# A change to a kernel

A Trainium2 kernel in raw Bass. Each change is traced through the code before it is run; then its result is given, and at the end why.

## The inputs

From the reference program:

~~~python
D_MODEL = 1024
BATCH = 1
SEQ = 1024
DEPTH = 2
A_HEADS = 8
A_HEAD_DIM = 64
A_WIDTH = A_HEADS * A_HEAD_DIM
IDX_HEADS = 8
IDX_DIM = 64
TOPK_MAX = 256
Q_BLOCK = 128
REL_BUCKETS = 32
REL_MAX_DIST = 128
B_HEADS = 4
B_KEY_DIM = 64
B_VAL_DIM = 128
B_KEY_WIDTH = B_HEADS * B_KEY_DIM
B_VAL_WIDTH = B_HEADS * B_VAL_DIM
GATE_RANK = 16
GATE_NORMALIZER = 16.0
GLA_CHUNK = 64
LRU_WIDTH = D_MODEL
LRU_BLOCKS = 4
LRU_BLOCK_DIM = LRU_WIDTH // LRU_BLOCKS
CONV_WIDTH = 4
LRU_C = 8.0
EPS = 1e-6
N_EVEN = (DEPTH + 1) // 2
N_ODD = DEPTH // 2
EVEN_SPLIT_SIZES = (
    A_WIDTH, A_WIDTH, A_WIDTH, A_WIDTH,
    IDX_HEADS * IDX_DIM, IDX_DIM, IDX_HEADS,
    B_KEY_WIDTH, B_KEY_WIDTH, B_VAL_WIDTH,
    B_VAL_WIDTH, GATE_RANK,
)
EVEN_IN = sum(EVEN_SPLIT_SIZES)
MIX_WIDTH_EVEN = A_WIDTH + B_VAL_WIDTH
kernel_name = "hybrid_dsa_gla_rglru_sandwich"
_drawn_inputs = setup_inputs
def setup_inputs(seed: int = 0) -> dict:
    key = jax.random.key(seed)
    ks = jax.random.split(key, 20)
    f32 = jnp.float32
    def nrm(k, shape, scale):
        return jax.random.normal(k, shape, f32) * scale
    u = jax.random.uniform(ks[16], (N_ODD, LRU_WIDTH), f32, 0.9, 0.999)
    a0 = u ** (1.0 / LRU_C)
    return {
        'x': nrm(ks[0], (BATCH, SEQ, D_MODEL), 1.0),
        'rel_bias': nrm(ks[1], (REL_BUCKETS, A_HEADS), 0.2),
        'pre_norm': 1.0 + nrm(ks[2], (DEPTH, D_MODEL), 0.05),
        'post_norm': 1.0 + nrm(ks[3], (DEPTH, D_MODEL), 0.05),
        'even_w_in': nrm(ks[4], (N_EVEN, D_MODEL, EVEN_IN), D_MODEL ** -0.5),
        'even_gate_w2': nrm(ks[5], (N_EVEN, GATE_RANK, B_KEY_WIDTH), GATE_RANK ** -0.5),
        'even_gate_b2': nrm(ks[6], (N_EVEN, B_KEY_WIDTH), 0.1),
        'even_w_out': nrm(ks[7], (N_EVEN, MIX_WIDTH_EVEN, D_MODEL), MIX_WIDTH_EVEN ** -0.5),
        'odd_w_in': nrm(ks[8], (N_ODD, D_MODEL, 2 * LRU_WIDTH), D_MODEL ** -0.5),
        'odd_conv_w': nrm(ks[9], (N_ODD, CONV_WIDTH, LRU_WIDTH), CONV_WIDTH ** -0.5),
        'odd_conv_b': nrm(ks[10], (N_ODD, LRU_WIDTH), 0.02),
        'odd_w_a': nrm(ks[11], (N_ODD, LRU_BLOCKS, LRU_BLOCK_DIM, LRU_BLOCK_DIM), LRU_BLOCK_DIM ** -0.5),
        'odd_b_a': nrm(ks[12], (N_ODD, LRU_WIDTH), 0.02),
        'odd_w_x': nrm(ks[13], (N_ODD, LRU_BLOCKS, LRU_BLOCK_DIM, LRU_BLOCK_DIM), LRU_BLOCK_DIM ** -0.5),
        'odd_b_x': nrm(ks[14], (N_ODD, LRU_WIDTH), 0.02),
        'odd_lambda': jnp.log(a0) - jnp.log1p(-a0),
        'odd_w_out': nrm(ks[15], (N_ODD, LRU_WIDTH, D_MODEL), LRU_WIDTH ** -0.5),
    }
def setup_inputs(seed=0):
    import zlib
    import numpy as np
    out = dict(_drawn_inputs(seed))
    spreads = {}
    factors = {'rel_bias': 3.087, 'odd_b_a': 22.387, 'odd_b_x': 8.0}
    for name, (base, spread) in spreads.items():
        noise = np.random.default_rng([zlib.crc32(name.encode()), seed]).standard_normal(out[name].shape)
        drawn = base * np.exp(spread * noise) if base else spread * noise
        out[name] = __import__('jax').numpy.asarray(drawn.astype(out[name].dtype))
    for name, factor in factors.items():
        out[name] = (out[name] * factor).astype(out[name].dtype)
    return out
~~~

## The kernel

This version passes the check below. Parts that the changes do not touch are left out, as marked.

~~~python
from contextlib import ExitStack, contextmanager
from itertools import zip_longest
import numpy as np
import concourse.bass as bass
from concourse import mybir
F32 = mybir.dt.float32
F32R = mybir.dt.float32r
BF16 = mybir.dt.bfloat16
I32 = mybir.dt.int32
ALU = mybir.AluOpType
ACT = mybir.ActivationFunctionType
P = 128
T = 1024
D = 1024
NT = T // P
KD = D // P
HALF = 512
A_HEADS, A_DIM = 8, 64
PAIRS = A_HEADS // 2
TOPK = 256
B_HEADS, B_KEY, B_VAL = 4, 64, 128
# ... lines 22 to 29 left out
NEG = -3.0e38
# ... lines 31 to 36 left out
BITS = 31
LOGIT_SCALE = (A_DIM ** -0.5, 1.0)
# ... lines 39 to 42 left out
        self.sem, self.n = sem, 0
# ... lines 44 to 56 left out
def build(nc, x, rel_bias, pre_norm, post_norm, even_w_in, even_gate_w2, gate_b2, even_w_out,
          odd_w_in, odd_channels, odd_w_a, odd_w_x, odd_w_out, near_buckets, out):
    ctx = ExitStack()
    KB = 1024
    BASE = 16512
    R0, R1, R2, R3 = BASE, BASE + 64 * KB, BASE + 128 * KB, BASE + 168 * KB
    R4 = R3 + 39424
    def at(name, shape, dt, offset):
        return nc.alloc_sbuf_tensor_at(name, shape, dt, offset=offset)
    def dram(name, shape):
        return nc.dram_tensor(name, shape, F32).ap()
    def sem(name):
        return ctx.enter_context(nc.semaphore(name))
# ... lines 70 to 105 left out
    v = at("v", [P, NT, A_HEADS * A_DIM], F32, R3 + (o1 + 3 * P) * 4 + 4 * KB)
    def score_of(qb):
        return score[:, sc_off[qb]:sc_off[qb] + (qb + 1) * P]
    def mask_of(qb):
        return score_of(qb) if qb in QBS else low_mask[:, qb * P:(2 * qb + 1) * P]
# ... lines 111 to 116 stand in the diff
    rej = at("rej", [P, 6], I32, SM + 32)
    cnt = at("cnt", [P, 6], F32, SM + 64)
    need = at("need", [P, 6], F32, SM + 96)
    eqt = at("eqt", [P, T], BF16, R1 + 60 * KB)
    rank = at("rank", [P, T], F32, R1 + 56 * KB)
    junk1 = at("junk1", [P, 3, T], BF16, R1 + 56 * KB)
    kdec = at("kdec", [P, 2, T], F32, R1 + 48 * KB)
    g_a = at("g_a", [P, T], F32, R1 + 36 * KB)
# ... lines 125 to 127 left out
    kn = at("kn", [P, 2, 2, P], F32, R1 + 44 * KB)
    g_d = at("g_d", [P, T], F32, R1 + 32 * KB)
    gjunk = at("gjunk", [P, B_HEADS, B_VAL], BF16, R2 + 19 * KB)
# ... lines 131 to 133 left out
    att = at("att", [P, 2, B_HEADS, P], F32, R2 + 32 * KB)
    state = at("state", [P, 4, 2, B_VAL], F32, R2 + 36 * KB)
    g_st = at("g_st", [P, 2, B_HEADS * B_VAL], F32, R1 + 32 * KB)
    qkH = [at("qkH0", [P, 2, T], F32R, R1 + 16 * KB), at("qkH1", [P, 2, T], F32R, R2 + 16 * KB)]
    qkL = [at("qkL0", [P, 2, T], F32R, R1 + 24 * KB), at("qkL1", [P, 2, T], F32R, R2 + 32 * KB)]
    prob = at("prob", [P, 4, T], F32, R1 + 36 * KB)
# ... lines 140 to 149 stand in the diff
    xt1 = at("xt1", [P, 2, D], F32, R3)
    tmp1 = at("tmp1", [P, 2, D], F32, R3 + 8 * KB)
# ... lines 152 to 155 left out
    h1H = at("h1H", [P, KD, T], F32R, R1 + 16 * KB)
    h1L = [at("h1L0", [P, KD // 2, T], F32R, R1), at("h1L1", [P, KD // 2, T], F32R, R1 + 48 * KB)]
# ... lines 158 to 171 left out
    w2_at += [(R1 + 8 * i * KB, R1 + (8 * i + 4) * KB) for i in range(KD - 3)]
# ... lines 173 to 177 left out
    junk3 = at("junk3", [P, D], BF16, R3 + 29 * KB)
    ident = at("ident", [P, P], F32, R4)
# ... lines 180 to 186 stand in the diff
    odd_par = small[:, 68:132]
    conv_w = small[:, 68:100].rearrange("p (c j) -> p c j", j=4)
    conv_b, bias_a, bias_x = small[:, 100:108], small[:, 108:116], small[:, 116:124]
    lam, lam_e, lam_p, lam_n = (small[:, 124 + 8 * n:132 + 8 * n] for n in range(4))
    lam_z = small[:, 164:172]
    ps = ctx.enter_context(nc.psum_tensor("ps", [P, 8, HALF], F32))
    bias_d = dram("bias_d", [A_HEADS, P, 3 * P])
    gate_d = dram("gate_d", [KD, P, T])
    gla_d = dram("gla_d", [T, B_HEADS * B_VAL])
# ... lines 196 to 200 left out
    C_AV, C_BV, C_BQK, C_AG, C_BG, C_PAIR, C_WOE, C_ODD, C_WOO = 4, 8, 12, 16, 20, 24, 32, 40, 56
# ... lines 202 to 217 left out
    def copy_count(*key):
        return sum(k[0] not in BY_DVE for k in PRODUCTS[:nth_product(*key) + 1])
# ... lines 220 to 252 left out
    gate_out = [sem("gate_out0"), sem("gate_out1")]
    w2_in = sem("w2_in")
# ... lines 255 to 260 stand in the diff
    near_ready = sem("near_ready")
# ... lines 262 to 268 stand in the diff
    b_turned, b_gated = sem("b_turned"), sem("b_gated")
    row_in, units_begun = sem("row_in"), sem("units_begun")
# ... lines 271 to 273 left out
    par_in, lam_1, lam_3 = sem("par_in"), sem("lam_1"), sem("lam_3")
# ... lines 275 to 279 left out
        sem(n) for n in ("gate_full", "gate_sig", "decay_done", "tanh_done", "ratio_done", "mult_done", "y_done"))
    x2_in, o2_out = [sem("x2_in0"), sem("x2_in1")], [sem("o2_out0"), sem("o2_out1")]
    ys_hi, ys_lo, mix2_full, post2_rms, post2_done, x2_ready = (sem(n) for n in ("ys_hi", "ys_lo", "mix2_full", "post2_rms", "post2_done", "x2_ready"))
    dve_step, act_step, pool_step, pe_step = sem("dve_step"), sem("act_step"), sem("pool_step"), sem("pe_step")
# ... lines 284 to 300 left out
    NW = PAIRS * NT
    BLOCKS, blocks_of = [], []
    for n in range(NW):
# ... lines 304 to 309 left out
        return 2 * e + n % 2
    def column_of(n, e):
# ... lines 312 to 320 stand in the diff
        FILLERS.append(parts[:count])
        for p, f, part in parts[:count]:
            ended[p, f] = a
        parts = parts[count:]
# ... lines 325 to 328 left out
    def _(sp):
# ... lines 330 to 368 left out
        sp.dma_start(ikH[64:P, :].bitcast(F32), ikH[0:64, :].bitcast(F32)).then_inc(ik_twice, 16)
        sp.dma_start(ikL[64:P, :].bitcast(F32), ikL[0:64, :].bitcast(F32)).then_inc(ik_twice, 16)
# ... lines 371 to 388 stand in the diff
                    sp.wait_ge(near_ready, 2 * ((p - 2) * NT + NT - 1) + e + 1)
                sp.dma_start(near[:, p % 2 * 2 + e, :], bass.AP(tensor=bias_d.tensor, offset=(2 * p + e) * P * 3 * P + P - 1,
# ... lines 391 to 434 stand in the diff
        load_b_gate(0)
# ... lines 436 to 438 left out
        for i in range(2):
            sp.dma_start(g_back[i][:, :, :], gla_d[i * HALF:(i + 1) * HALF, :].rearrange("(t p) n -> p t n", p=P)).then_inc(g_back_in[i], 16)
# ... lines 441 to 443 left out
        load_a_gate(3)
# ... lines 445 to 450 left out
        sp.wait_ge(out_done, NW)
# ... lines 452 to 494 left out
    def _(pool):
        def low(c):
            pool.wait_ge(w_hi, c + 1)
            if C_WOE <= c < C_ODD:
                k = c - C_WOE
                pool.tensor_tensor(woL[:, k, :], raw_row[:, c % 2, :], woH[:, k, :].bitcast(F32), ALU.subtract).then_inc(w_lo, 1)
            elif c >= C_WOO:
                k = c - C_WOO
                pool.tensor_tensor(w2oL[k][:, :], raw_row[:, c % 2, :], w2oH[k][:, :].bitcast(F32), ALU.subtract).then_inc(w_lo, 1)
            elif c >= C_ODD:
                s = (c - C_ODD) % 3
                pool.tensor_tensor(w_slot_L[s][:, :, :], raw[:, c % 2, :, :], w_slot_H[s][:, :, :].bitcast(F32), ALU.subtract).then_inc(w_lo, 1)
            else:
                s = dst_slot(c)
                pool.tensor_tensor(wL[:, s, :, :], raw[:, c % 2, :, :], wH[:, s, :, :].bitcast(F32), ALU.subtract).then_inc(w_lo, 1)
        pool.memset(ident[:, :], 0.0).then_inc(pool_step, 1)
        pool.memset(epst, EPS).then_inc(const_done, 1)
# ... lines 512 to 552 left out
        for c in range(C_BQK + 2, C_AG + 2):
            low(c)
# ... lines 555 to 571 stand in the diff
            pool.wait_ge(near_in[p % 2 * 2 + e], 16 * (p // 2 + 1))
# ... lines 573 to 586 left out
        for a in range(NW + 2):
            if a < NW:
# ... lines 589 to 598 stand in the diff
                        low(C_PAIR + 2 * p + j)
            if 25 <= a < 33:
                low(C_WOE + a - 25)
        low(C_ODD)
        low(C_ODD + 1)
# ... lines 604 to 621 left out
    def _(act):
        def high(c):
            act.wait_ge(raw_in[c % 2], 16 * (c // 2 + 1))
            if C_WOE <= c < C_ODD or c >= C_WOO:
                k = c - (C_WOE if c < C_ODD else C_WOO)
                if c < C_ODD:
                    act.wait_ge(proj_full, len(PRODUCTS))
                    act.activation(woH[:, k, :], raw_row[:, c % 2, :], ACT.Copy).then_inc(w_hi, 1)
                else:
# ... lines 631 to 633 left out
                    act.activation(w2oH[k][:, :], raw_row[:, c % 2, :], ACT.Copy).then_inc(w_hi, 1)
                return
            if c >= C_ODD:
# ... lines 637 to 641 left out
                act.activation(w_slot_H[i % 3][:, :, :], raw[:, c % 2, :, :], ACT.Copy).then_inc(w_hi, 1)
# ... lines 643 to 645 left out
            act.activation(wH[:, dst_slot(c), :, :], raw[:, c % 2, :, :], ACT.Copy).then_inc(w_hi, 1)
        steps = Tally(act_step)
        def own(ins):
            steps(ins)
            act.wait_ge(act_step, steps.n)
        def square(t, tile, ss, junk):
            own(act.activation(junk[:, :], tile, ACT.Square, accum_out=ss[:, t:t + 1]))
        def root(t, ss, done):
            act.activation(rms[:, t:t + 1], ss[:, t:t + 1], ACT.Sqrt, bias=epst, scale=1.0 / D).then_inc(done, 1)
# ... lines 655 to 662 left out
        def high_h(t):
            act.wait_ge(h_turned, t + 1)
            b = S_BANK[t % 2]
            act.activation(hH[:, :, t * P:(t + 1) * P], ps[:, b:b + 2, :].rearrange("p b (k n) -> p (b k) n", n=P),
                           ACT.Copy).then_inc(hh_done, 1)
        def high_mixed():
            act.wait_ge(mixed_in, 32)
            act.wait_ge(mixed_pad, 2)
            act.activation(mxH[:, :, :], rawm[:, :, :], ACT.Copy).then_inc(mixed_hi, 1)
        def high_first(q):
            c, hf = FIRST[q]
            cols = slice(hf * HALF, (hf + 1) * HALF)
            act.wait_ge(proj_full, q + 1)
            if c < C_AV:
                act.wait_ge(h_ready, c + 1)
                act.activation(iqH[:, c, cols], ps[:, q % 2, :], ACT.Copy).then_inc(proj_high, 1)
            else:
                act.activation(iwblr[0:A_HEADS, cols], ps[64:64 + A_HEADS, q % 2, :], ACT.Copy)
                act.activation(iwblr[IW_BLR_AT:IW_BLR_AT + RANK, cols], ps[IW_BLR_AT:IW_BLR_AT + RANK, q % 2, :], ACT.Copy)
                act.activation(ikH[0:64, cols], ps[0:64, q % 2, :], ACT.Copy).then_inc(proj_high, 1)
# ... lines 683 to 706 left out
        for q in range(3, 2 * N_IQ):
            high_first(q)
            if q == 3:
                act.wait_ge(bias_sum, 1)
                act.activation(brow[:, :], ps[0:A_HEADS, 7, 0:3 * P], ACT.Copy).then_inc(bias_row, 1)
                act.wait_ge(bias_row, 1)
                act.dma_start(bias_d, brow[:, :].unsqueeze(1).to_broadcast([A_HEADS, P, 3 * P])).then_inc(bias_out, 16)
# ... lines 714 to 727 left out
        def values_out(name, s, t):
# ... lines 729 to 731 left out
            act.activation(dst[:, t, s * NEAR:(s + 1) * NEAR], ps[:, q % 2, 0:NEAR], ACT.Copy).then_inc(proj_copied, 1)
# ... lines 733 to 752 left out
        for pr, g_l, g_n in ((0, g_a, g_b), (1, kdec[:, 1, :], g_b1)):
            for hf in range(2):
                q = nth_product("gate", pr, hf)
                act.wait_ge(proj_full, q + 1)
                act.activation(g_l[:, hf * HALF:(hf + 1) * HALF], ps[:, q % 2, :], ACT.Identity, bias=b2[:, pr:pr + 1]).then_inc(proj_copied, 1)
            act.wait_ge(proj_copied, copy_count("gate", pr, 1))
            own(act.activation(g_n[:, :], g_l[:, :], ACT.Abs))
            own(act.activation(g_n[:, :], g_n[:, :], ACT.Exp, scale=-1.0))
            act.activation(g_n[:, :], g_n[:, :], ACT.Ln, bias=onet).then_inc(ln_ready, 1)
        def exponents(pr):
# ... lines 763 to 765 left out
            act.activation(g_a[:, :], g_c[:, :], ACT.Exp, scale=1.0 / 16).then_inc(exp_ready, 1)
            act.activation(g_b[:, :], g_c[:, :], ACT.Exp, scale=-1.0 / 16).then_inc(exp_ready, 1)
            act.wait_ge(cum_ready, 2 * pr + 2)
            act.activation(g_d[:, :], g_d[:, :], ACT.Exp, scale=-1.0 / 16).then_inc(exp_ready, 1)
        for n, i in enumerate(BQK_ORDER):
            for hf in range(2):
                q = nth_product("bqk", i, hf)
                act.wait_ge(proj_full, q + 1)
                act.activation(bqk[:, i, hf * HALF:(hf + 1) * HALF], ps[:, q % 2, :], ACT.Copy).then_inc(proj_copied, 1)
# ... lines 775 to 777 left out
        def keys_out(t):
# ... lines 779 to 781 left out
            act.activation(kn[:, t % 2, :, :], ps[:, 2, 0:2 * P].rearrange("p (a n) -> p a n", a=2), ACT.Copy).then_inc(kn_ready, 1)
        def gla_result(u):
            act.wait_ge(o_full, u + 1)
            b = 4 + u % 2
            if u:
                act.wait_ge(o_out, u)
            if u >= 2:
                act.wait_ge(gla_out[u % 2], 16 * (u // 2))
            act.activation(g_st[:, u % 2, :], ps[:, b, :], ACT.Copy)
            for h in range(B_HEADS):
# ... lines 792 to 807 stand in the diff
                if i == gla_at(t)[0]:
                    keys_out(t)
# ... lines 810 to 815 stand in the diff
            if p >= 2:
                for e in range(2):
                    act.wait_ge(s_full[e], NT * (p - 1))
            act.activation(qkH[p % 2][:, j, hf * HALF:(hf + 1) * HALF], ps[:, PAIR_BANK(p, f), :], ACT.Copy,
                           scale=LOGIT_SCALE[j]).then_inc(proj_high, 1)
        def exponent(n, e):
            i, c, w = buffer_of(n, e), column_of(n, e), (n % NT + 1) * P
            act.wait_ge(max_ready[e], n + 1)
            act.activation(prob[:, i, 0:w], prob[:, i, 0:w], ACT.Exp, bias=nmx[:, c:c + 1],
                           accum_out=lsum[:, c:c + 1]).then_inc(exp_done[e], 1)
        def copy_turned(g, e):
# ... lines 827 to 833 left out
            act.activation(pT[:, e, 0:m * P], ps[:, TURN_BANK[e], 0:m * P], ACT.Copy).then_inc(turn_out, 1)
        for f in range(2):
            split_pair(0, f)
        for a in range(NW + 2):
# ... lines 838 to 843 left out
                        copy_turned(g, e)
# ... lines 845 to 860 stand in the diff
                high(C_WOE + a - 25)
        act.wait_ge(b_turned, len(B_PIECES))
# ... lines 863 to 865 left out
        act.wait_ge(b_gated, len(B_PIECES))
        def split_mix(t):
            if t >= 2:
                act.wait_ge(mix_full, t - 1)
            act.activation(msH[:, t % 2, :, :], mixT[:, :, t * P:(t + 1) * P], ACT.Copy).then_inc(ms_hi, 1)
        split_mix(0)
        split_mix(1)
        for t in range(NT + 1):
# ... lines 874 to 883 left out
            if t:
                u = t - 1
                act.wait_ge(h1_turned, u + 1)
                act.activation(h1H[:, :, u * P:(u + 1) * P], ps[:, 6:8, :].rearrange("p b (k n) -> p (b k) n", n=P),
                               ACT.Copy).then_inc(h1h_done, 1)
        act.wait_ge(xr_pad, 1)
        def xr_of(n, j, hf):
# ... lines 891 to 894 left out
            act.activation(xr[:, j, 3 + hf * HALF:3 + (hf + 1) * HALF], ps[:, ODD_BANK[i % 4], :], ACT.Copy).then_inc(xr_ready, 1)
        def xch_of(n, j):
# ... lines 897 to 899 left out
            act.activation(xcH[:, j, :], xc[:, j, :], ACT.Copy).then_inc(xch_done, 1)
        def gate_weights(n):
# ... lines 902 to 904 left out
            act.activation(gwH[:, :, :, :], gw_raw[:, :, :, :], ACT.Copy).then_inc(gw_hi, 1)
        def silu_of(n, j):
            if n:
                act.wait_ge(y_done, 2 * (n - 1) + j + 1)
            for hf in range(2):
                i = odd_half(n, 2 + j, hf)
                act.wait_ge(odd_full, i + 1)
                act.activation(silu_g[:, j, hf * HALF:(hf + 1) * HALF], ps[:, ODD_BANK[i % 4], :], ACT.Sigmoid).then_inc(sgg_done, 1)
        def sigmoids(n):
            if n:
                act.wait_ge(y_done, 2 * n)
            for j in range(2):
                for g, dst, bias in ((0, t_r, bias_a), (1, t_i, bias_x)):
                    act.wait_ge(gate_full, 4 * n + 2 * j + g + 1)
                    b = S_BANK[g]
                    act.activation(dst[:, j, :].rearrange("p (b w) -> p b w", b=2), ps[:, b:b + 2, :], ACT.Sigmoid,
                                   bias=bias[:, 2 * n + j:2 * n + j + 1]).then_inc(gate_sig, 1)
        def decays(n):
            act.wait_ge(gate_sig, 4 * n + 4)
            for j in range(2):
                J = 2 * n + j
                act.activation(t_a[:, j, :], t_r[:, j, :], ACT.Exp, scale=lam_n[:, J:J + 1])
                act.activation(y[:, J, :], t_r[:, j, :], ACT.Tanh, scale=lam_p[:, J:J + 1]).then_inc(tanh_done, 1)
        def roots(n):
            for j in range(2):
                act.wait_ge(ratio_done, 2 * n + j + 1)
                act.activation(t_r[:, j, :], y[:, 2 * n + j, :], ACT.Sqrt).then_inc(mult_done, 1)
        def split_y(k):
# ... lines 933 to 937 left out
            act.activation(ysH[k][:, :], y[:, k, :], ACT.Copy).then_inc(ys_hi, 1)
# ... lines 939 to 991 left out
    def _(dve):
        steps = Tally(dve_step)
        def own(ins):
            steps(ins)
            dve.wait_ge(dve_step, steps.n)
# ... lines 997 to 1009 left out
        def low_first(q):
            c, hf = FIRST[q]
            cols = slice(hf * HALF, (hf + 1) * HALF)
            dve.wait_ge(proj_high, q + 1)
            if c < C_AV:
                dve.wait_ge(h_ready, c + 5)
                dve.tensor_tensor(iqL[:, c, cols], ps[:, q % 2, :], iqH[:, c, cols].bitcast(F32), ALU.subtract).then_inc(proj_free, 1)
            else:
                dve.tensor_tensor(ikL[0:64, cols], ps[0:64, q % 2, :], ikH[0:64, cols].bitcast(F32), ALU.subtract).then_inc(proj_free, 1)
# ... lines 1019 to 1046 left out
        cand_f = cand[:, :].bitcast(F32)
        def count(qb, threshold, op, dst):
# ... lines 1049 to 1056 stand in the diff
                                             ALU.bitwise_xor, ALU.bitwise_xor))
            else:
                own(dve.tensor_tensor(cand[:, cols], cand[:, cols], rej[:, cols], ALU.bitwise_xor))
        def gates_summed(pr):
# ... lines 1061 to 1066 left out
            last = gc[:, :, CHUNK - 1:CHUNK].to_broadcast([P, NCH, CHUNK])
            dve.tensor_tensor(g_d[:, :].rearrange("p (c n) -> p c n", n=CHUNK), gc, last, ALU.subtract).then_inc(cum_ready, 1)
        def keys_decayed(pr):
            dve.wait_ge(exp_ready, 3 * pr + 1)
            dve.wait_ge(proj_copied, copy_count("bqk", 2 + pr, 1))
            dve.tensor_copy(decay[:, pr, :], g_a[:, CHUNK - 1:T:CHUNK])
            dve.scalar_tensor_tensor(bqk[:, pr, :], bqk[:, pr, :], B_KEY ** -0.5, g_a[:, :], ALU.mult, ALU.mult)
            dve.wait_ge(exp_ready, 3 * pr + 2)
# ... lines 1075 to 1084 stand in the diff
            if t >= 2:
                dve.wait_ge(o_full, t - 1)
            dve.copy_predicated(att[:, t % 2, :, :], tri[:, :].unsqueeze(1).to_broadcast([P, B_HEADS, P]),
                                ps[:, 3, :].rearrange("p (h n) -> p h n", h=B_HEADS)).then_inc(att_ready, 1)
            for c in (2 * t, 2 * t + 1):
# ... lines 1090 to 1096 left out
                for pr in range(2):
                    for e in range(2):
                        rows = slice(64 * e, 64 * e + 64)
                        ins = dve.scalar_tensor_tensor(state[rows, (c + 1) % 4, pr, :], state[rows, c % 4, pr, :],
                                                       decay[rows, pr, c:c + 1],
                                                       ps[rows, 6 + c % 2, pr * 2 * B_VAL + e * B_VAL:pr * 2 * B_VAL + (e + 1) * B_VAL],
                                                       ALU.mult, ALU.add)
                ins.then_inc(st_ready, 1)
        def beside(n):
# ... lines 1106 to 1111 left out
            if n == 32:
                keys_decayed(1)
# ... lines 1114 to 1121 stand in the diff
            dve.wait_ge(dve_step, steps.n)
        own(dve.tensor_scalar(rej[:, :], cnt[:, :], float(TOPK), -1.0, ALU.is_lt, ALU.mult))
        own(dve.tensor_scalar(cand[:, :], rej[:, :], 1 << 30, None, ALU.bitwise_xor))
        for g in range(2):
            for qb in GROUPS[g]:
# ... lines 1127 to 1141 stand in the diff
            dve.wait_ge(dve_step, steps.n)
        own(dve.tensor_scalar(need[:, :], cnt[:, :], -1.0, float(TOPK), ALU.mult, ALU.add))
        def make_mask(qb):
# ... lines 1145 to 1147 left out
            own(dve.tensor_tensor_scan(rank[:, 0:w], onet.to_broadcast([P, w]), eqt[:, 0:w], 0.0, ALU.mult, ALU.add))
# ... lines 1149 to 1167 left out
        def low_pair_result(p, f):
            hf, j = divmod(f, 2)
            cols = slice(hf * HALF, (hf + 1) * HALF)
# ... lines 1171 to 1173 left out
        def masked(n, e):
            i, c, qb = buffer_of(n, e), column_of(n, e), n % NT
            w = (qb + 1) * P
            banks, wb = pieces(w)
            b = S_BANK[e]
            dve.wait_ge(s_full[e], n + 1)
            dve.wait_ge(near_ready, 2 * n + e + 1)
            if n >= 2:
                dve.wait_ge(turn_full, 2 * blocks_of[n - 2][-1] + e + 1)
            dve.tensor_tensor_reduce(out=prob[:, i, 0:w].rearrange("p (b w) -> p b w", b=banks),
                                     in0=ps[:, b:b + banks, 0:wb],
                                     in1=mask_of(qb).rearrange("p (b w) -> p b w", b=banks),
                                     scale=1.0, scalar=NEG, op0=ALU.add, op1=ALU.max,
                                     accum_out=mx[:, c:c + 1]).then_inc(s_masked[e], 1)
            dve.wait_ge(s_masked[e], n + 1)
            dve.tensor_scalar(nmx[:, c:c + 1], mx[:, c:c + 1], -1.0, None, ALU.mult).then_inc(max_ready[e], 1)
        def inverses(n):
# ... lines 1191 to 1200 stand in the diff
        def gate_a(p, cols):
            dve.wait_ge(a_gate_in, 16 * (p + 1))
            dve.wait_ge(out_done, p * NT + cols.stop // P)
            return dve.tensor_tensor(mixT[:, p, cols], mixT[:, p, cols], a_gate[:, cols], ALU.mult)
        def gate_b(i):
            j, hf = B_PIECES[i]
            cols = slice(hf * HALF, (hf + 1) * HALF)
            dve.wait_ge(b_gate_in[j], 16)
            dve.wait_ge(b_turned, i + 1)
            dve.tensor_tensor(mixT[:, KD // 2 + j, cols], ps[:, 0, :], mixT[:, KD // 2 + j, cols], ALU.mult).then_inc(b_gated, 1)
        for f in range(2):
            low_pair_result(0, f)
        for a in range(NW + 3):
# ... lines 1214 to 1242 stand in the diff
        dve.wait_ge(row_in, 32)
        def after(t, b, weight, full_rms, xt, tmp, x_in_sems, posts, xs, wait_out=None):
            dve.wait_ge(full_rms, t + 1)
            own(dve.reciprocal(rstd[:, t:t + 1], rms[:, t:t + 1]))
            if wait_out is not None:
# ... lines 1248 to 1252 left out
            dst = xt if wait_out is None else tmp
# ... lines 1254 to 1296 left out
        def silu_half(n, j, hf):
            i = odd_half(n, 2 + j, hf)
            cols = slice(hf * HALF, (hf + 1) * HALF)
            dve.wait_ge(sgg_done, evictions(i)[1])
            dve.tensor_tensor(silu_g[:, j, cols], ps[:, ODD_BANK[i % 4], :], silu_g[:, j, cols], ALU.mult).then_inc(silu_g_done, 1)
# ... lines 1302 to 1340 left out
        for hf in range(2):
# ... lines 1342 to 1348 left out
        for hf in range(2):
# ... lines 1350 to 1360 left out
    def _(pe):
        steps = Tally(pe_step)
        def own(ins):
            steps(ins)
            pe.wait_ge(pe_step, steps.n)
# ... lines 1366 to 1370 left out
        def weights_first(bank, weights, hf, xs=(lambda k: hH[:, k, :], lambda k: hL[:, k, :]), ks=range(KD)):
            cols = slice(hf * HALF, (hf + 1) * HALF)
# ... lines 1373 to 1375 left out
        def bank_free(q):
# ... lines 1377 to 1379 left out
            else:
                pe.wait_ge(proj_copied, copy_count(*key))
# ... lines 1382 to 1432 left out
        def head_product(e, b, w, q, k):
# ... lines 1434 to 1436 left out
            for i in range(banks):
                cols = slice(i * wb, (i + 1) * wb)
# ... lines 1439 to 1509 left out
        def gla_output(u):
            pe.wait_ge(att_ready, u + 1)
            pe.wait_ge(st_ready, 2 * u + 1)
            if u >= 2:
                pe.wait_ge(o_out, u - 1)
            for h in (0, 2, 1, 3):
                cols = slice(h * B_VAL, (h + 1) * B_VAL)
# ... lines 1517 to 1534 left out
        def pair_part(p, f, part):
            hf, j = divmod(f, 2)
            if part == 0:
                pe.wait_ge(w_lo, C_PAIR + 2 * p + j + 1)
                if (p, f) == (0, 0):
                    pe.wait_ge(proj_copied, copy_count("g", C_PAIR - 1, 1))
                elif (p, f) == (0, 1):
                    pe.wait_ge(st_ready, NCH - 2)
                else:
                    pe.wait_ge(proj_free, low_count("pair", p, f) - 1)
            last = weights_first(PAIR_BANK(p, f), (wH[:, j], wL[:, j]), hf, ks=range(2 * part, 2 * part + 2))
            if part == 3:
                last.then_inc(proj_full, 1)
# ... lines 1548 to 1559 left out
        def turn(g):
            n, first, m = BLOCKS[g]
            for e in range(2):
                if first == 0:
                    pe.wait_ge(exp_done[e], n + 1)
                if g:
                    pe.wait_ge(turn_out, 2 * (g - 1) + e + 1)
                for i in range(m):
                    last = pe.transpose(ps[:, TURN_BANK[e], i * P:(i + 1) * P],
# ... lines 1569 to 1581 stand in the diff
            pe.wait_ge(turn_out, 2 * g + 2)
            for i in range(m):
                kb = first + i
                both = [pe.matmul(ps[e * A_DIM:(e + 1) * A_DIM, 7, 0:P], v[:, kb, (2 * p + e) * A_DIM:(2 * p + e + 1) * A_DIM],
                                  pT[:, e, i * P:(i + 1) * P], start=kb == 0, stop=kb == qb) for e in range(2)]
            for ins in both:
# ... lines 1588 to 1594 stand in the diff
                pe.wait_ge(proj_free, low_count("pair", PAIRS - 1, 3))
            for t in range(NT // 2):
                last = pe.transpose(ps[:, 0, t * P:(t + 1) * P], g_back[hf][:, t, j * P:(j + 1) * P], ident[:, :])
            last.then_inc(b_turned, 1)
        for f in range(2):
            for part in range(4):
                pair_part(0, f, part)
        pe.wait_ge(o_out, NT)
        for a in range(NW + 2):
            parts = filler(a)
            groups = blocks_of[a - 2] if a >= 2 else []
            for g in groups[:1]:
# ... lines 1607 to 1619 stand in the diff
            if piece_at(a) is not None:
                turn_gla(piece_at(a))
        turn_gla(len(B_PIECES) - 1)
        pe.wait_ge(out_done, NW)
        pe.wait_ge(w_lo, C_ODD)
        def out_tile(t, s, mh, ml, woh, wol, lo_done, freed, full):
            pe.wait_ge(lo_done, t + 1)
            if freed is not None:
                pe.wait_ge(freed, t - 1)
            for hf in range(2):
                cols = slice(hf * HALF, (hf + 1) * HALF)
                for k in range(KD):
                    last = three(ps[:, S_BANK[s] + hf, :], (mh[:, s, k, :], ml[:, s, k, :]), (woh[:, k, cols], wol[:, k, cols]), k, KD)
# ... lines 1633 to 1660 left out
        def block_gates(n):
            pe.wait_ge(xcl_done, 2 * n + 2)
            pe.wait_ge(gw_lo, n + 1)
            for j in range(2):
                for g in range(2):
                    if 4 * n + 2 * j >= 2:
                        pe.wait_ge(gate_sig, 4 * n + 2 * j + g - 1)
                    for hf in range(2):
                        cols = slice(hf * HALF, (hf + 1) * HALF)
# ... lines 1670 to 1687 left out
        def final_part(t, k):
            toks = slice(t * P, (t + 1) * P)
            for hf in range(2):
                cols = slice(hf * HALF, (hf + 1) * HALF)
# ... lines 1692 to 1747 left out
~~~

## The check

Each version is built for the chip and then run in the instruction-level simulator with its race detector on. The run must end, and the outputs must be finite and agree with the reference within bounds. A version can fail by a data race, a semaphore race, a deadlock, NaN or inf, wrong values, a read of memory that it has not written, or a refusal by the build. The simulator fills memory that was never written with NaN and refuses most reads of bytes that still belong to an earlier tile. The race detector takes semaphore waits and drains, with what follows from them, as order. Queue order serves between TensorE's matmuls and transposes, except in the row-tile case below; on another engine it does not order a compute instruction's write after an earlier compute instruction's read, whatever the distance. It also counts as data races, when nothing orders them, two engines on one PSUM bank and 32-partition quadrant, reads included; two matmuls from different row tiles of one tiling mode into one bank and quadrant; and two Pool instructions in which different Q7 cores both read or both write the same 16 partitions, the cores being counted from each operand's start partition. A wait on an engine's compute instruction covers its earlier compute instructions. Most reads of SBUF or PSUM bytes last written under another tensor's name are refused, padding included.

## Change 1, to the kernel above

~~~diff
--- before.py
+++ after.py
@@ -111,6 +111,7 @@
     bqk = at("bqk", [P, 4, T], F32, R1)
     bv = at("bv", [P, NT, B_HEADS * B_VAL], F32, R1 + 16 * KB)
     gst = at("gst", [P, 2, HALF], F32, R1 + 40 * KB)
+    g_sig = at("g_sig", [P, HALF], F32, R1 + 46 * KB)
     wq = at("wq", [P, NT, A_HEADS], F32, R1 + 62 * KB)
     SM = R1 + 62 * KB + 256
     cand = at("cand", [P, 6], I32, SM)
@@ -140,10 +141,9 @@
     pT = at("pT", [P, 2, HALF], F32, R1 + 32 * KB)
     near = at("near", [P, 4, NEAR], F32, R1 + 52 * KB)
     mixT = at("mixT", [P, KD, T], F32, R1)
-    g_raw = at("g_raw", [P, T], F32, R1 + 8 * KB)
-    g_sig = at("g_sig", [P, T], F32, R1 + 12 * KB)
     a_gate = at("a_gate", [P, T], F32, R1 + 56 * KB)
-    rl_wide = at("rl_wide", [P, P], F32, R1 + 63 * KB)
+    rl_wide = at("rl_wide", [P, P], F32, R1 + 62 * KB + 512)
+    rl = at("rl", [P, 2, 2, A_DIM], F32, R1 + 63 * KB)
     g_back = [at(f"g_back{i}", [P, NT // 2, B_HEADS * B_VAL], F32, R2 + off * KB) for i, off in enumerate((8, 24))]
     msH = at("msH", [P, 2, KD, P], F32R, R2 + 16 * KB)
     msL = at("msL", [P, 2, KD, P], F32R, R2 + 32 * KB)
@@ -180,7 +180,7 @@
     small = at("small", [P, 200], F32, R4 + 512)
     epst, onet = small[:, 0:1], small[:, 1:2]
     ssq, rms, rstd = small[:, 2:10], small[:, 10:18], small[:, 18:26]
-    mx, nmx, lsum, rl = small[:, 176:180], small[:, 180:184], small[:, 30:34], small[:, 172:176]
+    mx, nmx, lsum = small[:, 176:180], small[:, 180:184], small[:, 30:34]
     b2 = small[:, 34:36]
     decay = small[:, 36:68].rearrange("p (a c) -> p a c", a=2)
     gssq, grms, grstd = small[:, 68:100], small[:, 100:132], small[:, 132:164]
@@ -255,6 +255,7 @@
     gla_const, ln_ready, cum_ready, exp_ready, decs_ready = (sem(n) for n in ("gla_const", "ln_ready", "cum_ready", "exp_ready", "decs_ready"))
     kn_full, kn_ready, att_full, att_ready, u_full, st_ready, o_full, o_out, gla_norm, gla_scaled = (
         sem(n) for n in ("kn_full", "kn_ready", "att_full", "att_ready", "u_full", "st_ready", "o_full", "o_out", "gla_norm", "gla_scaled"))
+    silu_done = sem("silu_done")
     gla_root, proj_copied = sem("gla_root"), sem("proj_copied")
     gla_out = [sem("gla_out0"), sem("gla_out1")]
     near_in = [sem(f"near_in{i}") for i in range(4)]
@@ -262,7 +263,6 @@
     s_full, s_masked, max_ready, exp_done = ([sem(f"{n}{e}") for e in range(2)] for n in ("s_full", "s_masked", "max_ready", "exp_done"))
     turn_full, turn_out, pv_done, out_done = sem("turn_full"), sem("turn_out"), sem("pv_done"), sem("out_done")
     rl_ready, rl_full = sem("rl_ready"), sem("rl_full")
-    g_raw_in, g_sig_done, silu_done, silu_out = (sem(n) for n in ("g_raw_in", "g_sig_done", "silu_done", "silu_out"))
     a_gate_in, a_gated = sem("a_gate_in"), sem("a_gated")
     b_gate_in = [sem(f"b_gate_in{j}") for j in range(KD // 2)]
     g_back_in = [sem("g_back_in0"), sem("g_back_in1")]
@@ -312,9 +312,7 @@
         return n % 2 * 2 + e
     B_PIECES = [(j, hf) for j in range(KD // 2) for hf in range(2)]
     def piece_at(a):
-        return a - 27 if 0 <= a - 27 < len(B_PIECES) else None
-    def silu_at(a):
-        return a // 2 if a % 2 and 0 <= a < 2 * KD else None
+        return a - 28 if 0 <= a - 28 < len(B_PIECES) else None
     parts = [(p, f, part) for p in range(PAIRS) for f in range(4) for part in range(4)][8:]
     FILLERS, ended = [], {}
     for a, count in enumerate([4, 4, 2, 2, 2, 2, 4, 4] + [2] * 16):
@@ -371,18 +369,17 @@
         for c in range(8, C_AG + 3):
             load_raw(c)
         def store_gla(t):
-            sp.wait_ge(gla_scaled, t + 1)
+            sp.wait_ge(o_out, t + 1)
             sp.dma_start(gla_d[t * P:(t + 1) * P, :], g_st[:, t % 2, :]).then_inc(gla_out[t % 2], 16)
         for c in range(C_AG, C_PAIR):
             for hf in range(2):
-                sp.wait_ge(proj_copied, copy_count("g", c, hf))
+                sp.wait_ge(silu_done, 2 * (c - C_AG) + hf + 1)
                 sp.dma_start(gate_d[c - C_AG, :, hf * HALF:(hf + 1) * HALF], gst[:, hf, :]).then_inc(gate_out[hf], 16)
                 if hf == 0 and c >= C_AG + 3:
                     store_gla(c - C_AG - 3)
             load_raw(c + 3)
         for t in range(5, NT):
             store_gla(t)
-        sp.dma_start(odd_par, odd_channels).then_inc(par_in, 16)
         def load_near(p):
             for e in range(2):
                 if p >= 2:
@@ -391,44 +388,31 @@
                                                                 ap=[[3 * P - 1, P], [1, NEAR]])).then_inc(near_in[p % 2 * 2 + e], 16)
         sp.wait_ge(bias_out, 16)
         sp.wait_ge(proj_full, nth_product("pair", 0, 0) + 1)
-        def gate_round_trip(k):
-            if k:
-                sp.wait_ge(silu_out, 16 * k)
-            else:
-                sp.wait_ge(o_out, NT)
-                for hf in range(2):
-                    sp.wait_ge(gate_out[hf], 16 * KD)
-            sp.dma_start(g_raw[:, :], gate_d[k]).then_inc(g_raw_in, 16)
-            sp.wait_ge(silu_done, k + 1)
-            sp.dma_start(gate_d[k], g_raw[:, :]).then_inc(silu_out, 16)
         def load_a_gate(p):
             if p:
                 sp.wait_ge(a_gated, p)
             else:
                 sp.wait_ge(mask_ready, len(QBS))
-                sp.wait_ge(silu_out, 16 * KD)
+                for hf in range(2):
+                    sp.wait_ge(gate_out[hf], 16 * KD)
             sp.dma_start(a_gate[:, :], gate_d[p]).then_inc(a_gate_in, 16)
         def load_b_gate(j):
             sp.dma_start(mixT[:, KD // 2 + j, :], gate_d[KD // 2 + j]).then_inc(b_gate_in[j], 16)
         load_near(0)
         load_near(1)
         load_raw(C_PAIR + 3)
-        gate_round_trip(0)
-        gate_round_trip(1)
         load_raw(C_PAIR + 4)
         load_raw(C_PAIR + 5)
-        gate_round_trip(2)
-        gate_round_trip(3)
+        sp.wait_ge(gla_norm, 1)
+        sp.dma_start(odd_par, odd_channels).then_inc(par_in, 16)
+        load_a_gate(0)
         load_near(2)
         load_raw(C_PAIR + 6)
         load_raw(C_PAIR + 7)
-        for k in range(4, KD):
-            gate_round_trip(k)
+        load_a_gate(1)
         load_near(3)
-        load_a_gate(0)
         load_raw(C_WOE)
         load_raw(C_WOE + 1)
-        load_a_gate(1)
         load_a_gate(2)
         for e in range(2):
             sp.wait_ge(s_full[e], NT * (PAIRS - 1))
@@ -555,17 +539,17 @@
         pool.wait_ge(decs_ready, 2)
         pool.memset(att[:, :, :, :], 0.0).then_inc(gla_const, 1)
         pool.memset(state[:, 0, :, :], 0.0).then_inc(gla_const, 1)
+        for i in range(KD):
+            for hf in range(2):
+                pool.wait_ge(proj_copied, copy_count("g", C_AG + i, hf))
+                pool.tensor_tensor(gst[:, hf, :], gst[:, hf, :], g_sig[:, :], ALU.mult).then_inc(silu_done, 1)
+            low(C_AG + 2 + i)
         def scale_gla(t):
-            pool.wait_ge(gla_norm, t + 1)
-            gn = g_st[:, t % 2, :].rearrange("p (h n) -> p h n", h=B_HEADS)
+            pool.wait_ge(gla_norm, 1)
+            pool.wait_ge(g_back_in[t // 4], 16)
+            gn = g_back[t // 4][:, t % 4, :].rearrange("p (h n) -> p h n", h=B_HEADS)
             rs = grstd[:, t * B_HEADS:(t + 1) * B_HEADS].unsqueeze(2).to_broadcast([P, B_HEADS, B_VAL])
             pool.tensor_tensor(gn, gn, rs, ALU.mult).then_inc(gla_scaled, 1)
-        for i in range(NT):
-            low(C_AG + 2 + i)
-            if i >= 2:
-                scale_gla(i - 2)
-        scale_gla(6)
-        scale_gla(7)
         def near_bias(n, e):
             p, qb = divmod(n, NT)
             w = min(NEAR, (qb + 1) * P)
@@ -589,10 +573,9 @@
                 near_bias(a, 1)
             if a + 1 < NW:
                 near_first(a + 1)
-            k = silu_at(a - 1)
-            if k is not None:
-                pool.wait_ge(g_sig_done, k + 1)
-                pool.tensor_tensor(g_raw[:, :], g_raw[:, :], g_sig[:, :], ALU.mult).then_inc(silu_done, 1)
+            if a in (26, 27):
+                for t in range(4):
+                    scale_gla(4 * (a - 26) + t)
             for p in range(1, PAIRS):
                 for j in range(2):
                     if a == ended[p - 1, 2 + j] + 1:
@@ -792,16 +775,16 @@
                 ins = act.activation(gjunk[:, h, :], ps[:, b, h * B_VAL:(h + 1) * B_VAL], ACT.Square,
                                      accum_out=gssq[:, u * B_HEADS + h:u * B_HEADS + h + 1])
             ins.then_inc(o_out, 1)
-            act.wait_ge(o_out, u + 1)
-            four = slice(u * B_HEADS, (u + 1) * B_HEADS)
-            act.activation(grms[:, four], gssq[:, four], ACT.Sqrt, bias=epst, scale=1.0 / B_VAL).then_inc(gla_root, 1)
         for i in range(16):
             c, hf = C_AG + i // 2, i % 2
             q = nth_product("g", c, hf)
             act.wait_ge(proj_full, q + 1)
             if c > C_AG:
                 act.wait_ge(gate_out[hf], 16 * (c - C_AG))
-            act.activation(gst[:, hf, :], ps[:, q % 2, :], ACT.Copy).then_inc(proj_copied, 1)
+            act.activation(gst[:, hf, :], ps[:, q % 2, :], ACT.Copy)
+            if i:
+                act.wait_ge(silu_done, i)
+            act.activation(g_sig[:, :], ps[:, q % 2, :], ACT.Sigmoid).then_inc(proj_copied, 1)
             if hf:
                 high(c + 2)
             for t in range(NT):
@@ -810,6 +793,8 @@
             for t in range(NT):
                 if i == gla_at(t)[2]:
                     gla_result(t)
+        act.wait_ge(o_out, NT)
+        act.activation(grms, gssq, ACT.Sqrt, bias=epst, scale=1.0 / B_VAL).then_inc(gla_root, 1)
         def split_pair(p, f):
             hf, j = divmod(f, 2)
             act.wait_ge(proj_full, nth_product("pair", p, f) + 1)
@@ -845,16 +830,13 @@
             if a < NW:
                 for e in range(2):
                     exponent(a, e)
-            k = silu_at(a)
-            if k is not None:
-                act.wait_ge(g_raw_in, 16 * (k + 1))
-                act.activation(g_sig[:, :], g_raw[:, :], ACT.Sigmoid).then_inc(g_sig_done, 1)
             for p in range(1, PAIRS):
                 for j in range(2):
                     if a == ended[p - 1, 2 + j] + 1:
                         high(C_PAIR + 2 * p + j)
-            if a == 20:
+            if a == 30:
                 act.wait_ge(par_in, 16)
+                act.wait_ge(gla_scaled, NT)
                 own(act.activation(lam_e, lam, ACT.Abs))
                 act.activation(lam_e, lam_e, ACT.Exp, scale=-1.0).then_inc(lam_1, 1)
             if 25 <= a < 33:
@@ -1049,8 +1031,9 @@
             j = COL[qb]
             return steps(dve.tensor_scalar(junk1[:, j % 3, 0:(qb + 1) * P], score_of(qb), threshold, None, op, ALU.add,
                                            accum_out=dst[:, j:j + 1]))
-        def settle(g, i):
-            cols = slice(3 * g, 3 * g + 3)
+        def settle(i):
+            cols = slice(0, 6)
+            dve.wait_ge(dve_step, steps.n)
             own(dve.tensor_scalar(rej[:, cols], cnt[:, cols], float(TOPK), float(1 << (BITS - 1 - i)), ALU.is_lt, ALU.mult))
             if i < BITS - 1:
                 own(dve.scalar_tensor_tensor(cand[:, cols], cand[:, cols], 1 << (BITS - 2 - i), rej[:, cols],
@@ -1075,10 +1058,6 @@
             dve.tensor_tensor(kdec[:, pr, :], bqk[:, 2 + pr, :], g_b[:, :], ALU.mult)
             dve.wait_ge(exp_ready, 3 * pr + 3)
             dve.tensor_tensor(bqk[:, 2 + pr, :], bqk[:, 2 + pr, :], g_d[:, :], ALU.mult).then_inc(decs_ready, 1)
-        def norm_of(t):
-            dve.wait_ge(gla_root, t + 1)
-            four = slice(t * B_HEADS, (t + 1) * B_HEADS)
-            dve.reciprocal(grstd[:, four], grms[:, four]).then_inc(gla_norm, 1)
         def gla_step(t):
             dve.wait_ge(gla_const, 4)
             dve.wait_ge(att_full, t + 1)
@@ -1114,8 +1093,6 @@
             for t in range(NT):
                 if n == 34 + 3 * t:
                     gla_step(t)
-                if n == 39 + 3 * t:
-                    norm_of(t)
         for g in range(2):
             for qb in GROUPS[g]:
                 count(qb, 0.0, ALU.is_ge, cnt)
@@ -1127,15 +1104,16 @@
                 count(qb, cand_f[:, COL[qb]:COL[qb] + 1], ALU.is_ge, cnt)
             dve.wait_ge(dve_step, steps.n)
         for i in range(BITS - 1):
+            settle(i)
             for g in range(2):
-                settle(g, i)
                 for qb in GROUPS[g]:
+                    if g:
+                        dve.wait_ge(dve_step, steps.n - 2)
                     count(qb, cand_f[:, COL[qb]:COL[qb] + 1], ALU.is_ge, cnt)
                 beside(2 * i + g)
         for n in range(2 * (BITS - 1), 2 * BITS):
             beside(n)
-        for g in range(2):
-            settle(g, BITS - 1)
+        settle(BITS - 1)
         for g in range(2):
             for qb in GROUPS[g]:
                 count(qb, cand_f[:, COL[qb]:COL[qb] + 1], ALU.is_gt, cnt)
@@ -1191,10 +1169,10 @@
             c = column_of(n, 0)
             for e in range(2):
                 dve.wait_ge(exp_done[e], n + 1)
-            dve.reciprocal(rl[:, c:c + 2], lsum[:, c:c + 2]).then_inc(rl_ready, 1)
+            dve.reciprocal(rl[:, n % 2, :, :], lsum[:, c:c + 2].unsqueeze(2).to_broadcast([P, 2, A_DIM])).then_inc(rl_ready, 1)
         def attended(n):
             p, qb = divmod(n, NT)
-            dve.wait_ge(rl_full, 2 * n + 2)
+            dve.wait_ge(rl_full, n + 1)
             dve.wait_ge(pv_done, 2 * (blocks_of[n][-1] + 1))
             own(dve.tensor_copy(rl_wide[:, :], ps[:, 7, P:2 * P]))
             dve.tensor_tensor(mixT[:, p, qb * P:(qb + 1) * P], ps[:, 7, 0:P], rl_wide[:, :], ALU.mult).then_inc(out_done, 1)
@@ -1214,29 +1192,29 @@
             if a == 0:
                 for hf in range(2):
                     dve.wait_ge(gate_out[hf], 16 * KD)
-            if a == 2 * NT + 3:
-                dve.wait_ge(silu_out, 16 * KD)
             if a >= 3:
                 attended(a - 3)
-            if a < NW:
-                masked(a, 0)
             for p, f in ended:
                 if ended[p, f] == a - 1:
                     low_pair_result(p, f)
             if a < NW:
+                masked(a, 0)
                 masked(a, 1)
+            if a == 0:
+                dve.wait_ge(gla_root, 1)
+                dve.reciprocal(grstd, grms).then_inc(gla_norm, 1)
             if 0 <= a - 1 < NW:
                 inverses(a - 1)
             if piece_at(a - 1) is not None:
                 gate_b(piece_at(a - 1))
-            for p, when in ((0, 18), (1, 20), (2, 27)):
+            for p, when in ((0, 12), (1, 20), (2, 28)):
                 if a == when:
                     gate_a(p, slice(0, T)).then_inc(a_gated, 1)
             if a == NW + 1:
                 gate_a(PAIRS - 1, slice(0, T - 2 * P))
             if a + 2 < NT:
                 make_mask(a + 2)
-            if a == 26:
+            if a == NW:
                 odd_decay()
         gate_b(len(B_PIECES) - 1)
         gate_a(PAIRS - 1, slice(T - 2 * P, T)).then_inc(a_gated, 1)
@@ -1569,13 +1547,10 @@
                                         prob[:, buffer_of(n, e), (first + i) * P:(first + i + 1) * P], ident[:, :])
                 last.then_inc(turn_full, 1)
         def spread_inverse(n):
-            c = column_of(n, 0)
             pe.wait_ge(rl_ready, n + 1)
             if n:
                 pe.wait_ge(out_done, n)
-            for e in range(2):
-                pe.matmul(ps[e * A_DIM:(e + 1) * A_DIM, 7, P:2 * P], rl[:, c + e:c + e + 1].to_broadcast([P, A_DIM]), ident[:, :],
-                          start=True, stop=True).then_inc(rl_full, 1)
+            pe.transpose(ps[:, 7, P:2 * P], rl[:, n % 2, :, :], ident[:, :]).then_inc(rl_full, 1)
         def weigh(g):
             n, first, m = BLOCKS[g]
             p, qb = divmod(n, NT)
@@ -1588,7 +1563,7 @@
                 ins.then_inc(pv_done, 1)
         def turn_gla(i):
             j, hf = B_PIECES[i]
-            pe.wait_ge(g_back_in[hf], 16)
+            pe.wait_ge(gla_scaled, 4 * hf + 4)
             if i:
                 pe.wait_ge(b_gated, i)
             else:
@@ -1607,13 +1582,13 @@
                 turn(g)
             if a < NW:
                 head_logits(a)
-            for g in groups[1:]:
-                turn(g)
             for i, g in enumerate(groups):
-                if parts:
-                    pair_part(*parts.pop(0))
                 if i == 0:
                     spread_inverse(a - 2)
+                else:
+                    turn(g)
+                    if parts:
+                        pair_part(*parts.pop(0))
                 weigh(g)
             for part in parts:
                 pair_part(*part)
~~~

### Trace

1. The diff, hunk by hunk.
- `g_sig` shrinks to [P, 512] at R1+46K. `g_raw` goes. `rl_wide` moves to R1+62K+512. `rl` becomes [P,2,2,64] at R1+63K.
- `rl` leaves `small`. `silu_done` is redeclared, and `g_raw_in`, `g_sig_done` and `silu_out` go.
- `piece_at` changes from `a - 27` to `a - 28`, and `silu_at` goes.
- SP: `store_gla` waits `o_out`, gate stores wait `silu_done`, the round trips go, and `odd_par` and the `a_gate` loads move.
- Pool: silu multiplies now run in the g loop, and `scale_gla` works on `g_back` at a = 26 and 27.
- ACT: a sigmoid into `g_sig` beside each gate copy, one `gla_root`, and the lambda work at a = 30.
- DVE: `settle(i)` covers six columns, `norm_of` becomes one reciprocal, `rl` is broadcast, and `low_pair_result`, `gate_a` and `odd_decay` move.
- PE: a transpose in `spread_inverse`, `turn_gla` waits `gla_scaled`, and the turn, part and weigh order changes.

2. Space. `kn` takes R1+44K..46K, `g_sig` 46K..48K and `kdec` starts at 48K. `rl_wide` takes 62K+512..63K and `rl` 63K..64K, which ends at R2. `need` ends at 62K+256+96+24, below `rl_wide`. The addresses of `g_b`, `g_b1` and `g_c` are left out, so whether 46K..48K had an earlier user cannot be settled here.

3. Silu chain. ACT i=0 writes `gst[:,0]`, then `g_sig`, and the sigmoid increments `proj_copied`. Pool waits `copy_count("g", 16, 0)`, multiplies, and `silu_done` becomes 1. ACT i=1 waits `silu_done` 1 before it rewrites `g_sig`. In the middle, i=6 waits `gate_out[0]` 48 and `silu_done` 6. At i=15 it waits 15. Pool's `low(18+k)` needs `high(18+k)`, issued at ACT i=2k+1, before ACT needs `silu_done` 2k+3. No cycle appears. `prob` later covers `g_sig`, and DVE at a=0 waits `gate_out` 16*8 on both, each sent after its silu.

4. `g_st`: the store waits `o_out` t+1, which covers ACT's earlier copy. `gla_result(u)` still waits `gla_out[u % 2]`. SP's `store_gla(0)` follows `silu_done` 7, that is ACT i=6, the same trip as the old wait on `proj_copied`. The ordering holds.

5. Parameter columns. `odd_par` (68:132) covers `gssq` and `grms`. SP waits `gla_norm` 1, raised after the reciprocal reads `grms`, itself after the root read `gssq`. `lam_e` (132:140) lies on `grstd`, and ACT at a=30 waits `gla_scaled` 8, so Pool's reads are over. DVE's `odd_decay` at a=32 comes after that.

6. `rl` slots. `inverses(n)` writes slot n%2 in trip n+1, and slot reuse by n+2 falls in trip n+3, after `attended(n)` waited `rl_full` n+1. PE adds one increment per n. The transpose gives out[64e+d, token] = rl[token, e, d], the value the two matmuls gave. A transpose also clears bank 7's written bits, but it precedes the first `weigh` of that n, whose first matmul has `start`. The Trainium skill's PSUM page says a `first_mm` clear covers a whole bank by the quadrants written, so this order matters, and it is kept.

7. PE order. With two groups: `turn(g0)`, `head_logits`, `spread_inverse`, `weigh(g0)`, `turn(g1)`, a part, `weigh(g1)`. `masked(a)` waits for `turn(g1)`, which needs `out_done` a-2 from `attended(a-3)`, placed first in DVE trip a. `low_pair_result` before `masked(a, 0)` needs ACT's split, whose line is left out. It already had to precede the exponents of trip a, because `masked(a, 1)` used to follow `low_pair_result`. No cycle.

8. SP's `load_a_gate(1)` waits `a_gated` 1, DVE trip 12, where `out_done` 8 is already met by `attended(7)` in trip 10. `load_a_gate(2)` follows trip 20. `load_near(3)` is needed by Pool around a=23. These are in time. Pool at a=26 waits `g_back_in[0]`; the three SP lines before that load are left out.

9. `settle(i)` is preceded by a wait on all counts. In g=1, each `count` waits `steps.n - 2`, covering reuse of `junk1` slots j%3: with 3 slots, the count three back is finished. The g=0 counts follow `settle`, which waited for everything. Closed.

10. Question: do all eight gla pieces still get turned? `B_PIECES` has 4*2 = 8 entries. `NW = PAIRS * NT` = 32. The PE loop is `for a in range(NW + 2)`, a = 0..33. `piece_at(28)` = 0 and `piece_at(33)` = 5, so the loop turns pieces 0..5. After it stands only `turn_gla(len(B_PIECES) - 1)`, piece 7. With the old offset 27, a=33 gave piece 6, so the loop and tail covered 0..7. Now piece 6 is never turned.

11. The DVE side: `for a in range(NW + 3)`, a = 0..34, with `gate_b(piece_at(a - 1))`. The last argument is `piece_at(33)` = 5. So `gate_b` runs for 0..5, then the tail runs `gate_b(7)`. Piece 6 is missing here too.

12. Semaphore values. After the loops `b_turned` is 6 and `b_gated` can reach 6. PE in `turn_gla(7)` executes `if i: pe.wait_ge(b_gated, i)`, a wait for 7. DVE in `gate_b(7)` executes `dve.wait_ge(b_turned, i + 1)`, a wait for 8. Only `gate_b` is shown raising `b_gated`, and its seventh increment is `gate_b(7)` itself, which waits on PE. PE waits at 7 with 6 present, and DVE waits at 8 with 6 present. ACT also stops at `act.wait_ge(b_turned, len(B_PIECES))`.

13. Weighing. The stall in step 12 follows from printed loop bounds on every schedule. The unseen earlier user of 46K..48K and the hidden SP lines give only possible faults. Wrong values from the skipped piece cannot surface, because the run never gets past the wait. The forecast is a hang near the end of the attention loop.

Verdict before the run: it deadlocks (chance of passing: 3 in 100).

### Result

The version deadlocked.

~~~text
DeadlockException: Deadlock detected!
simulate(): machine quiescent with 18 timeline(s) still parked — deadlock:
  Core 0: DVE waits for PE, PE waits for DVE.
  The program has branches, so an instruction said to be still to come may never run.
  Core 0: DVE is stuck at I-4133 (TensorTensor, kernel.py:1188): b_turned (Sem187) is 6 and must be >= 8. PE I-8639 (Matmult, kernel.py:1572) would add 1, but comes 3 instructions after I-8636, whe
~~~

## Trying a fix

Steps 10 to 12 found it: DVE's stuck TensorTensor is `gate_b(7)`, whose `i + 1` is the message's 8, with `b_turned` at 6. PE's line is cut before its wait. Both tails need piece 6; extending them keeps the new offset 28.

~~~diff
--- before.py
+++ after.py
@@ -1217,5 +1217,6 @@
             if a == NW:
                 odd_decay()
-        gate_b(len(B_PIECES) - 1)
+        for i in range(len(B_PIECES) - 2, len(B_PIECES)):
+            gate_b(i)
         gate_a(PAIRS - 1, slice(T - 2 * P, T)).then_inc(a_gated, 1)
         dve.wait_ge(row_in, 32)
@@ -1595,5 +1596,6 @@
             if piece_at(a) is not None:
                 turn_gla(piece_at(a))
-        turn_gla(len(B_PIECES) - 1)
+        for i in range(len(B_PIECES) - 2, len(B_PIECES)):
+            turn_gla(i)
         pe.wait_ge(out_done, NW)
         pe.wait_ge(w_lo, C_ODD)
~~~

Both loops cover pieces 0 to 5 and both tails now cover 6 and 7. PE turns 6 after `b_gated` 6, DVE gates it after `b_turned` 7, and piece 7 follows the same way, so both counts reach 8. No space changes. The remaining risk is a fault the hang hid, such as an earlier user of the bytes of `g_sig` or a left-out wait before `pT` covers `g_st`. Chance of passing: 82 in 100.

The patched version passed the check.

The run confirms that piece 6 was the whole fault as far as the simulator shows; the patched version was not run on a chip. The patch cures the fault: pieces 6 and 7 are now turned and gated, with no wait loosened. It keeps the offset 28 and gives up only piece 6's place inside the loops. Returning `piece_at` to `a - 27` would also cover every piece, but takes back a line of the change.

## Why change 1 failed

The deciding rule is that a wait must be reachable by the increments issued. It is settled by the code and the message. Before the change, offset 27 let PE's and DVE's loops reach piece 6, so tails fixed at the last piece were enough. A chip would hang too (not run): the Trainium skill's page on debugging hangs lists unsatisfiable semaphore waits as a usual cause.

The trace in hindsight. The forecast was right, by the true cause, and steps 10 to 12 decided it. Step 6 says "A transpose also clears bank 7's written bits": the PSUM page states a clear whatever the `first_mm` flag for transposes of 1- and 2-byte elements, while `rl` is F32, so that passage alone does not show it. Its conclusion rests on the order before `weigh`, which the code shows. Step 2 left the earlier user of 46K..48K open, step 7 leaned on an unprinted split, and step 8 on unprinted SP lines. The patched version keeps all of that code and passes the check, which answers those doubts for the simulator only.

To carry over. When a pipeline offset such as `piece_at` shifts, recompute the last index each engine's loop reaches and check that the fixed epilogue takes every remaining piece, counting the semaphore value its waits require.
